# A change to a kernel

A Trainium2 kernel in Tile. Each change is traced through the code before it is run; then its result is given, and at the end why.

## The inputs

From the reference program:

~~~python
D_MODEL = 1024
BATCH = 1
SEQ = 1024
DEPTH = 1
D_MIX = D_MODEL
ATT_HEADS = 8
HEAD_DIM = 64
D_ATT = ATT_HEADS * HEAD_DIM
D_CONV = D_MIX - D_ATT
DILATED_PATTERNS = ((128, 1), (512, 4), (2048, 16))
ROPE_THETA = 500000.0
ROT_DIM = HEAD_DIM // 4
CONV_WIDTH = 31
N_MEM = 256
XATT_HEADS = 4
XATT_HEAD_DIM = D_MODEL // XATT_HEADS
D_FF = 4 * D_MODEL
D_IN = 3 * D_ATT + 2 * D_CONV
EPS = 1e-6
NEG_INF = -1e30
GRID_W = 64
N_ATT_HEADS = 8
ATT_HEAD_DIM = 64
D_ATT_2 = N_ATT_HEADS * ATT_HEAD_DIM
WIN_H_MAX = 8
WIN_W = 16
Q_BLOCK_W = 16
KV_BLOCK_W = Q_BLOCK_W + WIN_W
N_COL_BLOCKS = GRID_W // Q_BLOCK_W
D_REC = D_MODEL
N_REC_BLOCKS = 16
REC_BLOCK = D_REC // N_REC_BLOCKS
CONV_W = 4
LRU_C = 8.0
N_DIR = 2
D_FF_2 = 4 * D_MODEL
D_IN_2 = 3 * D_ATT_2 + 2 * D_REC + 2 * D_MODEL
SPLITS = [int(v) for v in np.cumsum([D_ATT_2, D_ATT_2, D_ATT_2, D_REC, D_REC, D_MODEL])]
_drawn_inputs = setup_inputs
def setup_inputs(seed=0):
    out = dict(first_inputs(seed))
    for name, value in second_inputs(seed + 1).items():
        if name != "x":
            out[name + "_2"] = value
    return out
def setup_inputs(seed=0):
    import zlib
    import numpy as np
    out = dict(_drawn_inputs(seed))
    spreads = {}
    factors = {'norm_mix_g': 4.801,
     'conv_ln_g': 3.589,
     'conv_ln_b': 3.203,
     'norm_x_g': 8.0,
     'norm_mem_g': 8.0,
     'norm_mlp_g': 7.876,
     'rpb_2': 56.895,
     'b_rg_a_2': 28.092,
     'b_rg_i_2': 8.0}
    for name, (base, spread) in spreads.items():
        noise = np.random.default_rng([zlib.crc32(name.encode()), seed]).standard_normal(out[name].shape)
        drawn = base * np.exp(spread * noise) if base else spread * noise
        out[name] = __import__('jax').numpy.asarray(drawn.astype(out[name].dtype))
    for name, factor in factors.items():
        out[name] = (out[name] * factor).astype(out[name].dtype)
    return out
~~~

## The kernel

This version passes the check below. Parts that the changes do not touch are left out, as marked.

~~~python
import math
from collections import deque
from contextlib import ExitStack
import concourse.bass as bass
import concourse.tile as tile
from concourse import mybir
from concourse.masks import make_identity
F32 = mybir.dt.float32
F32R = mybir.dt.float32r
I32 = mybir.dt.int32
BF16 = mybir.dt.bfloat16
AF = mybir.ActivationFunctionType
ALU = mybir.AluOpType
AX = mybir.AxisListType.X
PSUM = bass.MemoryType.PSUM
DRAM = bass.MemoryType.DRAM
P = 128
S = 1024
# ... lines 19 to 26 left out
class Builder:
    def __init__(self, tc, ctx, ins, out):
        self.tc, self.nc, self.i, self.out = tc, tc.nc, ins, out
# ... lines 30 to 36 left out
        self.ps2 = pool("ps2", bufs=2, space=PSUM)
# ... lines 38 to 41 left out
        self.wlo = None
        self.banks = 2
        self.added = {}
        self.bg = deque()
    def nm(self, s="t"):
        self.n += 1
        return f"{s}{self.n}"
    def layout(self, ff):
        self.stage.close()
# ... lines 51 to 63 stand in the diff
            self.rpool = pool("ffr", 2)
            self.wpool2 = pool("ffw1", 4)
            self.prpool = pool("ffp", 3)
        else:
            self.wpool = pool("wsp", NW)
            self.rpool = pool("raw", 2)
            self.wk = pool("wk", 3)
    def pr(self, name="pr"):
        return (self.prpool if self.ff else self.wk).tile([P, 384], F32, tag="pr", name=self.nm(name), bufs=3)
    def slot(self, i, shape=(P, 1024), dt=F32, name="sl"):
        return self.slots.tile(list(shape), dt, tag=f"s{i}", name=self.nm(name))
    def mm(self):
        self.nmm += 1
        tag = ("mm", "pv", "sc")[self.nmm % self.banks] if self.wide else "mm"
        return self.ps2.tile([P, 512], F32, tag=tag, name=self.nm("mm"))
    def pv(self):
        return self.ps2.tile([P, 512], F32, tag="pv", name=self.nm("pv"))
    def sc(self):
        return self.ps2.tile([P, 512], F32, tag="sc", name=self.nm("sc"))
    def tp(self):
        return self.ps2.tile([P, 512], F32, tag="tp", name=self.nm("tp"))
    def t2k(self, shape=(P, 512), dt=F32):
        return self.wk.tile(list(shape), dt, tag="t2k", name=self.nm("t2k"), bufs=12 if self.ff else 4)
    def ev(self, shape=(P, 512), dt=F32):
        return self.wk.tile(list(shape), dt, tag="ev", name=self.nm("ev"), bufs=2)
    def small(self, n=1, tag="s1", bufs=None):
        return self.sm.tile([P, n], F32, tag=f"{tag}_{n}", name=self.nm("sm"), bufs=bufs or (4 if n < 8 else 2))
    def pump(self, us, after=None):
        with ExitStack() if after is None else self.tc.issue_after(after.ins):
            while self.bg and us > 0:
                cost, fn = self.bg.popleft()
# ... lines 95 to 98 left out
    def split(self, hi, lo, src, scale=None, eng=None):
        nc = self.nc
        if scale is None:
            nc.scalar.activation(hi, src, AF.Copy)
            (eng or nc.vector).tensor_tensor(out=lo, in0=src, in1=fp(hi), op=ALU.subtract)
        else:
            nc.scalar.activation(hi, src, AF.Copy, scale=scale)
            nc.vector.scalar_tensor_tensor(
                out=lo, in0=src, scalar=scale, in1=fp(hi), op0=ALU.mult, op1=ALU.subtract
            )
    def wtile(self, shape, dt=F32R, name="w"):
        return self.wpool.tile(list(shape), dt, tag="w", name=self.nm(name))
    def w_s(self, *parts):
        tiles = []
        for hf in range(2):
            raw = self.rpool.tile([P, 4, 256], F32, tag="raw", name=self.nm("raw"))
# ... lines 115 to 123 left out
            self.split(hi, lo, raw, eng=self.wlo)
            tiles.append((hi, lo))
        def get(k, c0, c1):
            hi, lo = tiles[k // 4]
            return hi[:, k % 4, c0:c1], lo[:, k % 4, c0:c1]
        return get
    def w_t(self, w):
        raw = self.rpool.tile([P, 1024], F32, tag="raw", name=self.nm("raw"))
        self.wq.dma_start(out=raw, in_=w)
        hi, lo = self.wtile([P, 1024]), self.wtile([P, 1024])
        self.split(hi, lo, raw)
        return hi, lo
    def mm3(self, ps, pairs):
        nc = self.nc
        n = len(pairs)
        for i, ((sh, sl), (mh, ml)) in enumerate(pairs):
            nc.tensor.matmul(ps, sh, mh, start=(i == 0), stop=False)
            nc.tensor.matmul(ps, sh, ml, start=False, stop=False)
            self.last = nc.tensor.matmul(ps, sl, mh, start=False, stop=(i == n - 1))
    def halves(self, *slots, nk=KT, name="x"):
        n = nk // 2
        res = []
        for s in slots:
            hi = [self.slot(s[q], (P, 2, 512), F32R, name + "h") for q in range(n)]
            lo = [self.slot(s[n + q], (P, 2, 512), F32R, name + "l") for q in range(n)]
            res.append([(hi[k // 2][:, k % 2, :], lo[k // 2][:, k % 2, :]) for k in range(nk)])
        return res
    def gemm_s(self, w, c0, xT, evac, js=(0, 1)):
        nc = self.nc
        if not self.wide and len(js) > 1:
            for j in js:
                self.gemm_s(w, c0, xT, evac, (j,))
            return
        pj = {j: self.mm() for j in js}
        nk = len(xT[0])
        for k in range(nk):
            wh, wl = w(k, c0, c0 + P)
            for q in range(3):
                for j in js:
                    xh, xl = xT[j][k]
                    a, b = ((wh, xh), (wh, xl), (wl, xh))[q]
                    self.last = nc.tensor.matmul(pj[j], a, b, start=(k == 0 and q == 0), stop=(k == nk - 1 and q == 2))
        with self.tc.high_priority(offset=400):
            for j in js:
                evac(j, pj[j])
    def tok(self, xT, t):
        o = (t % 4) * P
        return [tuple(a[:, o : o + P] for a in x) for x in xT[t // 4]]
    def down(self, h, ts, chunk, ws, tok0=0, scale=None):
        part = lambda c, t: c[:, t * P - tok0 : t * P - tok0 + P] if not isinstance(c, list) else c[t // 4][:, t % 4 * P : t % 4 * P + P]
        for t in ts:
            for n in range(2):
                ps = self.mm()
                self.mm3(
                    ps,
                    [
                        ((part(ch, t), part(cl, t)), (wh[:, n * 512 : n * 512 + 512], wl[:, n * 512 : n * 512 + 512]))
                        for (ch, cl), (wh, wl) in zip(chunk, ws)
# ... lines 182 to 184 left out
                if scale is None:
                    self.added[t] = self.nc.vector.tensor_tensor(out=hs, in0=hs, in1=ps, op=ALU.add)
                else:
                    self.added[t] = self.nc.vector.scalar_tensor_tensor(
                        out=hs, in0=ps, scalar=scale[:, t : t + 1], in1=hs, op0=ALU.mult, op1=ALU.add
                    )
    def transposes(self, dst, srcs):
        for i, s in enumerate(srcs):
            self.nc.tensor.transpose(dst[:, i * P : (i + 1) * P], s, self.ident)
    def rsqrt(self, v, n=1):
        nc = self.nc
        r, t, hv = (self.small(8, f"rs{i}", bufs=4)[:, :n] for i in range(3))
        ts = lambda o, a, s1, s2, p0, p1: nc.vector.tensor_scalar(out=o, in0=a, scalar1=s1, scalar2=s2, op0=p0, op1=p1)
        tt = lambda o, a, q: nc.vector.tensor_tensor(out=o, in0=a, in1=q, op=ALU.mult)
# ... lines 199 to 201 left out
        for _ in range(3):
# ... lines 203 to 209 left out
    def mean_sq(self, out, src, junks=None):
        nc = self.nc
        for t, x in enumerate(src):
            junk = junks[t] if junks else self.t2k((P, 1024), BF16)
            nc.scalar.activation(junk, x, AF.Square, accum_out=out[:, t : t + 1])
        nc.vector.tensor_scalar(out=out, in0=out, scalar1=1.0 / D, scalar2=EPS, op0=ALU.mult, op1=ALU.add)
    def rms(self, src, junks=None):
        ms = self.small(8, "ms", bufs=4)[:, : len(src)]
        self.mean_sq(ms, src, junks)
        return self.rsqrt(ms, len(src))
    def to_T(self, srcs, g0, g, xT, ahead=400):
        o = (g0 % 4) * P
        with self.tc.high_priority(offset=ahead):
            for k in range(KT):
                ps = self.sc() if k % 2 else self.tp()
                self.transposes(ps, [y[:, k * P : (k + 1) * P] for y in srcs])
                hi, lo = xT[g0 // 4][k]
                self.split(hi[:, o : o + 256], lo[:, o : o + 256], ps[:, :256], scale=g[:, k : k + 1])
# ... lines 228 to 254 left out
        ps = self.tp()
# ... lines 256 to 313 left out
def mix_part(b):
# ... lines 315 to 329 left out
    xT = b.halves(range(0, 8), range(8, 16))
# ... lines 331 to 387 left out
    for p in range(4):
        w = b.w_s(w_in[:, p * P : p * P + P], w_in[:, 512 + p * P : 512 + p * P + P])
        for half in range(2):
# ... lines 391 to 402 left out
            tt = lambda o, a, c, op: nc.vector.tensor_tensor(out=o, in0=a, in1=c, op=op)
# ... lines 404 to 454 left out
    last = []
# ... lines 456 to 493 left out
def dilated_pair(b, p, masks, result):
# ... lines 495 to 511 left out
    for c in range(4):
        o = vA[c // 2][(c % 2) * 64 : (c % 2) * 64 + 64]
        for t0, n, l0 in ((0, 1, 0), (1, 6, 16), (7, 1, 192)):
            src = bass.AP(vap.tensor, vap.offset + (c * 256 + l0) * 512 + p * P, [[512, 64], [32 * 512, n], [1, P]])
# ... lines 516 to 521 left out
    def unit(hh, kind, t):
# ... lines 523 to 550 left out
        def values(pt, kb):
            if kb == 0 and t % 4 == 0:
                pvs[0] = b.pv().rearrange("p (u n) -> p u n", u=4)
            pv = pvs[0]
            nc.tensor.matmul(pv[:, t % 4, 0:96], pt[:, kb, :], vs[kb][:, vo : vo + 96], start=(kb == 0), stop=(kb == 1))
            if kb == 1 and t % 4 == 3:
                nc.scalar.copy(out=O[kind][:, t - 3 : t + 1, hh, :], in_=pv[:, :, f0 - vo : f0 - vo + 64])
        return scores, values
    attend(b, [unit(hh, kind, t) for hh in range(2) for kind in (1, 0) for t in range(8)], 2, lambda: b.pump(1.2))
    tt = lambda o, a, c, op: nc.vector.tensor_tensor(out=o, in0=a, in1=c, op=op)
# ... lines 561 to 569 left out
    tt(eA, M, nA, ALU.subtract)
    tt(eB, M, nB, ALU.subtract)
# ... lines 572 to 583 left out
    for kind, o_ in enumerate(O):
        wb = wc[:, kind * 16 : kind * 16 + 16].rearrange("p (h t) -> p t h", h=2).unsqueeze(3).broadcast_to([P, 8, 2, 64])
        tt(o_, o_, wb, ALU.mult)
    for j in range(2):
        at = b.t2k()
        ps = b.tp()
# ... lines 590 to 593 left out
        ps = b.tp()
# ... lines 595 to 597 left out
        result(p, j, lambda hi, lo: b.split(v3(hi), v3(lo), at.rearrange("p (c l) -> p l c", c=4)))
def softmax_probs(b, sc, msk, nm, den, n):
    pr = b.pr("pr")[:, :n]
    b.nc.vector.tensor_tensor_reduce(
        out=sc, in0=sc, in1=msk, scale=-1.0, scalar=3e38, op0=ALU.add, op1=ALU.min, accum_out=nm
    )
    b.nc.scalar.activation(pr, sc, AF.Exp, scale=-1.0, bias=nm, accum_out=den)
    return pr
def transposed(b, pr, nb, on_act):
# ... lines 607 to 610 left out
    pt = b.wk.tile([P, 3, P], F32, tag="pt", name=b.nm("pt"), bufs=3)[:, :nb, :]
    src = tp[:, : nb * P].rearrange("p (q n) -> p q n", q=nb)
    if on_act:
        b.nc.scalar.copy(out=pt, in_=src)
    else:
        b.nc.vector.tensor_copy(out=pt, in_=src)
# ... lines 617 to 633 left out
def cross_part(b, h):
    nc, i = b.nc, b.i
    b.banks = 2
    xT = b.halves(range(0, 8), range(8, 16))
    rr = b.rsqrt(b.raw_T(h, b.g_x, xT), NT)
    lru_consts(b)
    pend = None
    for hd in range(4):
# ... lines 642 to 648 left out
        def proj(j):
            xq[j] = tuple(b.slot(24 + (j * 2 + s), (P, 2, 512), F32R, "xq") for s in range(2))
            for m in range(2):
                b.gemm_s(
                    w, m * P, xT, lambda j_, ps: b.split(xq[j_][0][:, m, :], xq[j_][1][:, m, :], ps, scale=0.0625), js=(j,)
                )
                b.drain()
        def soft(j):
            qh, ql = xq[j]
            pTs = [b.tp() for _ in range(2)]
            for t4 in range(4):
# ... lines 660 to 662 left out
                nm, den, rd = b.small(1, "nm"), b.small(1, "den"), b.small(1, "rd")
                r = rr[:, 4 * j + t4 : 4 * j + t4 + 1]
                nc.vector.tensor_reduce(out=nm, in_=sc[:, :256], axis=AX, op=ALU.max, negate=True)
                nc.vector.tensor_tensor(out=nm, in0=nm, in1=r, op=ALU.mult)
                pr = b.pr("pr")[:, :256]
                nc.scalar.activation(pr, sc[:, :256], AF.Exp, scale=r, bias=nm, accum_out=den)
# ... lines 669 to 673 left out
            for kb in range(2):
                hi, lo = b.t2k(dt=F32R), b.t2k(dt=F32R)
                b.split(hi, lo, pTs[kb])
                pT.append((hi, lo))
            return pT
        def values(pT):
            oh, ol = (b.slot(28 + s, (P, 2, 512), F32R, "xo") for s in range(2))
            for m in range(2):
                ps = b.mm()
                b.mm3(ps, [((xv[:, kb, 0, m * P : m * P + P], xv[:, kb, 1, m * P : m * P + P]), pT[kb]) for kb in range(2)])
                b.split(oh[:, m, :], ol[:, m, :], ps)
            return [(oh[:, m, :], ol[:, m, :]) for m in range(2)]
        proj(0)
        p0 = soft(0)
# ... lines 688 to 691 left out
        o0 = values(p0)
        p1 = soft(1)
        b.down(h, range(4), o0, wo, tok0=0)
        pend = (values(p1), wo)
    b.down(h, range(4, 8), *pend, tok0=512)
def ff_part(b, h, g, w_up, w_down, side=()):
    b.layout("up")
    hid = b.dram.tile([32, P, S], F32, name=b.nm("hid_d"))
    h_d = b.dram.tile([S, D], F32, name=b.nm("h_d"))
    ff_up(b, h, g, w_up, hid, h_d, side)
    b.layout("down")
    return ff_down(b, h_d, hid, w_down)
def ff_up(b, h, g, w_up, hid, h_d, side):
# ... lines 705 to 710 stand in the diff
            b.wq.dma_start(
                out=raw[k],
                in_=w_up[k * 512 : (k + 1) * 512, c * 256 : (c + 1) * 256].rearrange("(k p) n -> p k n", p=P),
# ... lines 714 to 724 stand in the diff
        part(5, s1)
        tt(blk(1, 0), blk(0, 0), blk(1, 0), ALU.subtract)
        tt(s1, s1, blk(0, 0), ALU.subtract)
        part(6, s1)
        tt(blk(0, 1), blk(0, 1), s1, ALU.subtract)
        part(3, blk(0, 1))
        part(7, blk(1, 0))
# ... lines 732 to 744 stand in the diff
            if t % 2 == 0:
                ys = [b.slot(12 + t + q, name="xn") for q in range(2)]
                r = b.rms(h[t : t + 2], ys)
            y = ys[t % 2]
            nc.vector.tensor_scalar(out=y, in0=h[t], scalar1=r[:, t % 2 : t % 2 + 1], scalar2=None, op0=ALU.mult)
            nc.gpsimd.dma_start(out=h_d[t * P : (t + 1) * P, :], in_=h[t])
            out.append(y)
        return out
    def turned(xn, k, at):
        r = b.slot(at, (P, 2, 512), name="r")
        for n in range(2):
# ... lines 756 to 758 left out
            nc.scalar.activation(r[:, n], ps, AF.Copy, scale=g[:, kk : kk + 1])
        return r[:, 0], r[:, 1]
    r1 = []
    with b.tc.high_priority(offset=400):
        xn = normed(0)
        for k in range(4):
            r1.append(turned(xn, k, 8 + k))
            xpart(1, k, r1[k][0])
            xpart(2, k, r1[k][1])
# ... lines 768 to 799 stand in the diff
        if opens:
            banks[c, bank] = b.ps2.tile([P, 512], F32, tag={"a": "mm", "b": "pv", "c": "sc"}[bank], name=b.nm("ff"))
        ps = banks[c, bank]
        wh, wl = W[c][i]
        for k in range(4):
            xh, xl = X[i][k]
            for q, (l, r) in enumerate(((wh, xh), (wh, xl), (wl, xh))):
                b.last = nc.tensor.matmul(
                    ps, l[:, k, :], r, start=(opens and k == 0 and q == 0), stop=(k == 3 and q == 2), skip_group_check=True
                )
        with b.tc.high_priority(offset=400):
            if i == 1:
                sums[c, 1] = b.t2k()
                nc.scalar.copy(out=sums[c, 1], in_=ps)
                return
            if i in (5, 6):
# ... lines 816 to 845 stand in the diff
def ff_down(b, h_d, hid, w_down):
    nc = b.nc
    C = 16
    tt = lambda o, x, y, op: nc.vector.tensor_tensor(out=o, in0=x, in1=y, op=op)
    lsrc = lambda i, k, c: hid[2 * c + k, :, i * 512 : (i + 1) * 512]
    rsrc = lambda k, n, c: w_down[(2 * c + k) * P : (2 * c + k + 1) * P, n * 512 : (n + 1) * 512]
    def kept(tile):
        ts = [tile(q) for q in range(C // 2)]
        return [ts[c // 2][:, c % 2, :] for c in range(C)]
    slot = lambda i: b.slot(i, (P, 2, 512), name="keep")
    A = kept(slot)
    B = kept(lambda q: slot(8 + q))
    Z = kept(lambda q: slot(24 + q) if q < 7 else b.keeps[8])
    Y = kept(lambda q: b.keeps[q])
# ... lines 860 to 862 left out
    def dma(dst, src):
        with ExitStack() if state["dma"] is None else b.tc.issue_after(state["dma"].ins):
            state["dma"] = nc.sync.dma_start(out=dst, in_=src)
    def stream(key, src):
        flow[key] = b.xpool.tile([P, 512], F32, tag="x", name=b.nm("x"))
        dma(flow[key], src)
# ... lines 869 to 872 left out
    sub, add = ALU.subtract, ALU.add
    prods = [
        dict(s1=[(0, lambda c: lsrc(0, 0, c))], keep=[(A, lambda c: rsrc(0, 0, c))], left=0, right=A,
             to=((0, 0), (0, 1), (1, 0), (1, 1))),
        dict(keep=[(B, lambda c: lsrc(1, 0, c)), (Z, lambda c: lsrc(1, 1, c)), (Y, lambda c: rsrc(0, 1, c))],
             sums=[(Z, B, Z, add), (A, Y, A, sub)], left=Z, right=A, to=((0, 1), (1, 1))),
        dict(s0=[(1, lambda c: lsrc(0, 0, c)), (2, lambda c: rsrc(1, 1, c))],
             sums=[(B, 1, B, sub), (Y, 2, Y, sub)], left=B, right=Y, to=((1, 0), (1, 1))),
        dict(s0=[(3, lambda c: lsrc(0, 0, c))], keep=[(B, lambda c: rsrc(1, 1, c))],
             sums=[(Z, Z, 3, sub), (A, B, A, sub)], left=Z, right=A, to=((0, 1), (1, 0), (1, 1))),
        dict(keep=[(Y, lambda c: lsrc(0, 1, c))], sums=[(Z, Y, Z, sub)], left=Z, right=B, to=((0, 1),)),
        dict(keep=[(Z, lambda c: rsrc(1, 0, c))], left=Y, right=Z, to=((0, 0),)),
        dict(s1=[(4, lambda c: lsrc(1, 1, c))], sums=[(A, Z, A, sub)], left=4, right=A, to=((1, 0),)),
# ... lines 886 to 889 left out
    def loads(n, what):
        if n < len(steps):
            p, c = steps[n]
            for key, src in p.get(what, ()):
                if what == "keep":
                    dma(key[c], src(c))
                else:
                    stream((key, c), src(c))
    def sums(n):
        if n < len(steps):
            p, c = steps[n]
            for o, x, y, op in p.get("sums", ()):
                tt(at(o, c), at(x, c), at(y, c), op)
    def divide(n):
        if n < len(steps):
            p, c = steps[n]
            res = []
            for s, (x, pool) in enumerate(((p["left"], b.wpool), (p["right"], b.rpool))):
                if n >= len(steps) - LAST:
                    t = last_parts[2 * (len(steps) - 1 - n) + s]
                else:
                    t = pool.tile([P, 2, 512], F32R, tag="part", name=b.nm("part"))
                b.split(t[:, 0], t[:, 1], at(x, c))
                res.append((t[:, 0], t[:, 1]))
# ... lines 914 to 917 left out
    for n in range(-KEEP, len(steps)):
        loads(n + FLOW1, "s1") if n + FLOW1 >= 0 else None
        loads(n + FLOW, "s0") if n + FLOW >= 0 else None
        loads(n + KEEP, "keep") if n + KEEP >= 0 else None
        if 0 <= n < 16:
            residual(n)
        if n + SUM >= 0:
            sums(n + SUM)
        if n >= 0:
            for _ in range(-(-len(pend) // (C - n % C))):
                pend.popleft()()
        if 0 <= n + PART < len(steps) - LAST:
            divide(n + PART)
        if len(steps) - LAST <= n + LAST < len(steps):
# ... lines 932 to 938 stand in the diff
            continue
        p, c = steps[n]
        if c == 0:
            ps = [
                b.ps2.tile([P, 512], F32, tag=(("mm", "tp"), ("sc", "pv"))[n // C % 2][q % 2], name=b.nm("fd")) for q in range(4)
            ]
        def products(n, q, c):
            (lh, ll), (rh, rl) = parts[n]
            sl = slice(q * P, (q + 1) * P)
            for x, (l, r) in enumerate(((lh, rh), (lh, rl), (ll, rh))):
                last = nc.tensor.matmul(ps[q], l[:, sl], r, start=(c == 0 and x == 0), stop=(c == C - 1 and x == 2))
            return last
        if n < len(steps) - LAST:
            with b.tc.issue_after(b.last.ins):
                for q in range(4):
                    last = products(n, q, c)
            b.last = last
        elif n == len(steps) - LAST:
            for q in range(4):
                with b.tc.issue_after(b.last.ins):
                    for m in range(n, len(steps)):
                        last = products(m, q, steps[m][1])
                b.last = last
# ... lines 962 to 967 left out
    b.late = {4 + q: add for q, add in enumerate(pend)}
    return h
def finish(b, t, after):
    if t in b.late:
        with b.tc.high_priority(offset=400), b.tc.issue_after(after.ins):
# ... lines 973 to 975 left out
def final_norm(b, h, g, out):
    nc = b.nc
    last = None
    for t in range(NT):
        finish(b, t, last)
# ... lines 981 to 990 left out
        for n in range(2):
            sl = slice(n * 512, n * 512 + 512)
            last = nc.vector.scalar_tensor_tensor(
# ... lines 994 to 996 left out
def bias_tables(b):
# ... lines 998 to 1002 left out
    pairs = [(n, half, 2 * q) for n in range(3) for half in range(2) for q in range(4)]
# ... lines 1004 to 1012 left out
    def load(k):
        n, half, head = pairs[k]
        if head == 0:
            state["m", k // 4] = b.pr()
            nc.gpsimd.dma_start(out=state["m", k // 4], in_=i["c_maskN"][:, n, half])
        o = rap.offset + head * 544 + 32 - 8 * n + (128 if half else 0)
        state[k] = b.slot(22 + k % 2, (P, 2, 384), name="bt")
        nc.gpsimd.dma_start(out=state[k], in_=bass.AP(rap.tensor, o, [[8 * 544, P], [544, 2], [1, 384]]))
    def add(k):
# ... lines 1022 to 1028 stand in the diff
            if 0 <= q < len(pairs):
                add(q)
    def ahead(k):
        for q in (2 * k, 2 * k + 1):
            if q < len(pairs):
                load(q)
    return [(lambda: None, table)] + [(lambda k=k: step(k), lambda k=k: ahead(k)) for k in range(13)]
def lru_consts(b):
    nc, i, c = b.nc, b.i, b.cpool
# ... lines 1038 to 1043 left out
    ts = lambda o, a, s1, s2, p0, p1: nc.vector.tensor_scalar(out=o, in0=a, scalar1=s1, scalar2=s2, op0=p0, op1=p1)
    tt = lambda o, a, q, op: nc.vector.tensor_tensor(out=o, in0=a, in1=q, op=op)
# ... lines 1046 to 1073 left out
def block2(b, h):
    nc, i = b.nc, b.i
    tt = lambda o, a, q, op: nc.vector.tensor_tensor(out=o, in0=a, in1=q, op=op)
    stt = lambda o, a, s, q, p0, p1: nc.vector.scalar_tensor_tensor(out=o, in0=a, scalar=s, in1=q, op0=p0, op1=p1)
# ... lines 1078 to 1080 left out
    xT = b.halves(range(0, 8))
    last = None
    for g0 in range(0, NT, 4):
        ys = []
        v, rr = (b.small(8, n) for n in ("bv", "br"))
        for q in range(4):
            t = g0 + q
            finish(b, t, last)
            junk = b.t2k((P, 1024), BF16)
            nc.scalar.activation(junk, h[t], AF.Square, accum_out=v[:, q : q + 1])
            last = tt(h[t], h[t], gf, ALU.mult)
            junk = b.t2k((P, 1024), BF16)
# ... lines 1093 to 1095 left out
        r1 = b.rsqrt(v0, 4)
        tt(rr, r1, r1, ALU.mult)
        tt(rr, rr, v1, ALU.mult)
        nc.vector.tensor_scalar(out=v1, in0=rr, scalar1=1.0 / D, scalar2=EPS, op0=ALU.mult, op1=ALU.add)
        tt(rr, b.rsqrt(v1, 4), r1, ALU.mult)
        for q in range(4):
            t = g0 + q
            y = b.slot(12 + t if t < 4 else 22 + t, name="xn")
            last = nc.vector.tensor_scalar(out=y, in0=h[t], scalar1=rr[:, q : q + 1], scalar2=None, op0=ALU.mult)
            nc.scalar.activation(h[t], h[t], AF.Copy, scale=r1[:, q : q + 1])
            nc.scalar.dma_start(out=b.x1_d[t * P : (t + 1) * P, :], in_=h[t])
# ... lines 1107 to 1113 stand in the diff
    b.wlo = nc.gpsimd
    w_in = i["w_in_2"][0]
    b.v2_d = b.dram.tile([S, 512], F32, name="v2_d")
    b.qk2_d = b.dram.tile([4, 4, P, S], F32, name="qk2_d")
    b.th_d = b.dram.tile([16, P, S], F32, name="th_d")
    b.rec_d = b.dram.tile([2, 4, P, 2, 512], F32, name="rec_d")
    b.na_d = b.dram.tile([2, 2, 2, P, 2, 512], F32, name="na_d")
    b.pa_d = b.dram.tile([8, P, S], F32, name="pa_d")
    def v_chunk(n):
# ... lines 1123 to 1125 left out
        for t in range(NT):
            ps = b.mm()
            b.mm3(ps[:, :256], [(x, w(k, 0, 256)) for k, x in enumerate(b.tok(xT, t))])
            st = b.pr("st")[:, :256]
            with b.tc.high_priority(offset=400):
                tt(st, ps[:, :256], bv, ALU.add)
            nc.sync.dma_start(out=b.v2_d[t * P : (t + 1) * P, n * 256 : n * 256 + 256], in_=st)
    def qk_chunk(p):
        w = b.w_s(w_in[:, p * P : p * P + P], w_in[:, 512 + p * P : 512 + p * P + P])
        for isk in range(2):
            def ev(j, ps, isk=isk):
                y, hi, lo = b.t2k(), b.t2k(dt=F32R), b.t2k(dt=F32R)
                if isk:
                    nc.scalar.activation(y, ps, AF.Identity, bias=b.b_in[:, 4 + p : 5 + p])
                else:
                    nc.scalar.activation(
                        y.rearrange("p (n r c) -> p r n c", n=4, r=8), ps.rearrange("p (r n c) -> p r n c", r=8, n=4),
                        AF.Identity, bias=b.bin_q[:, p : p + 1], scale=0.125,
                    )
                b.split(hi, lo, y)
                for s, a in enumerate((hi, lo)):
                    nc.sync.dma_start(out=b.qk2_d[p, 2 * isk + s, :, j * 512 : j * 512 + 512], in_=fp(a))
            b.gemm_s(w, isk * P, xT, ev)
    def gate_chunk(q):
        w = b.w_s(w_in[:, 3584 + q * 256 : 3584 + q * 256 + 256])
        for mm in range(2):
            m = 2 * q + mm
            def ev(j, ps, m=m):
                th = b.ev()
                nc.scalar.activation(th, ps, AF.Tanh, scale=0.5, bias=b.bin_h[:, 28 + m : 29 + m])
                nc.scalar.dma_start(out=b.th_d[m, :, j * 512 : j * 512 + 512], in_=th)
            b.gemm_s(w, mm * P, xT, ev)
    GC = math.sqrt(2.0 / math.pi)
    gy, u, done = {}, {}, set()
    def until(step):
        while step not in done:
            b.bg.popleft()[1]()
    ws = {}
    def y_chunk(q, js=(0, 1)):
        if js[0] == 0:
            ws["y", q] = b.w_s(w_in[:, 2560 + q * 256 : 2560 + q * 256 + 256])
        for mm in range(2):
            m = 2 * q + mm
# ... lines 1169 to 1172 left out
            def ev(j, ps, m=m):
                y, y2 = b.t2k(), b.t2k()
# ... lines 1175 to 1180 left out
                nc.scalar.activation(y2, y2, AF.Tanh, scale=GC)
                stt(o, y2, 1.0, y, ALU.add, ALU.mult)
            b.gemm_s(ws["y", q], mm * P, xT, ev, js)
    def u_chunk(q, js=(0, 1)):
        if js[0] == 0:
            ws["u", q] = b.w_s(w_in[:, 1536 + q * 256 : 1536 + q * 256 + 256])
        for mm in range(2):
            m = 2 * q + mm
            if js[0] == 0:
                if m >= 2:
                    until(("conv", m - 2))
                u[m] = b.slot(16 + mm, name="u")
            def ev(j, ps, m=m):
                nc.scalar.activation(u[m][:, j * 512 : j * 512 + 512], ps, AF.Identity, bias=b.b_in[:, 12 + m : 13 + m])
            b.gemm_s(ws["u", q], mm * P, xT, ev, js)
            if js[-1] == 1:
                lru_ops(m)
    def lru_ops(m):
        st = {}
        def conv():
            uc = st["uc"] = b.slot(18 + m % 2, name="uc")
            wc = lambda j: b.conv_w2[:, j * 8 + m : j * 8 + m + 1]
            nc.scalar.activation(uc, u[m], AF.Identity, scale=wc(2), bias=b.conv_b2[:, m : m + 1])
            for j in (1, 0, 3):
                d = j - 2
                lo, hi = max(0, -d), S - max(0, d)
                stt(uc[:, lo:hi], u[m][:, lo + d : hi + d], wc(j), uc[:, lo:hi], ALU.mult, ALU.add)
            uh, ul = st["u"] = b.wtile([P, 1024]), b.wtile([P, 1024])
            b.split(uh, ul, uc)
            raw = b.rpool.tile([P, 4, P], F32, tag="raw", name=b.nm("raw"))
            nc.gpsimd.memset(raw, 0.0)
            for g, n in enumerate(("w_rg_a_2", "w_rg_i_2")):
# ... lines 1213 to 1217 left out
            wh, wl = st["w"] = b.wtile([P, 4, P]), b.wtile([P, 4, P])
            b.split(wh, wl, raw)
        def gates():
            (uh, ul), (wh, wl) = st["u"], st["w"]
            st["A"], st["C"] = {}, {}
            for dr in range(2):
                st["A"][dr] = b.slot(20 + dr, name="lruA")
                st["C"][dr] = b.slot(22 + dr, name="lruC")
                for g, (dst, bias) in enumerate(((st["A"][dr], b.ba_h), (st["C"][dr], b.bi_h))):
                    x = 2 * g + dr
                    for j in range(2):
                        ps = b.mm()
                        sl = slice(j * 512, j * 512 + 512)
                        b.mm3(ps, [((wh[:, x, :], wl[:, x, :]), (uh[:, sl], ul[:, sl]))])
                        nc.scalar.activation(dst[:, sl], ps, AF.Tanh, scale=0.5, bias=bias[:, dr * 8 + m : dr * 8 + m + 1])
            done.add(("conv", m))
        def chain(dr):
            A, C = st["A"][dr], st["C"][dr]
            B = b.slot((28, 30)[dr], name="lruB")
# ... lines 1237 to 1239 left out
            nc.scalar.activation(B, A, AF.Tanh, scale=sp2, bias=sp2)
            nc.scalar.activation(A, A, AF.Exp, scale=sp4n, bias=sp4n)
            nc.vector.tensor_scalar(out=B, in0=B, scalar1=0.0, scalar2=None, op0=ALU.max)
            nc.vector.tensor_scalar(out=A, in0=A, scalar1=0.5, scalar2=0.5, op0=ALU.mult, op1=ALU.add)
            stt(E, B, 1.0, A, ALU.add, ALU.mult)
            stt(E, E, 2.0, A, ALU.subtract, ALU.mult)
            nc.scalar.activation(A, B, AF.Sqrt)
            stt(C, C, 1.0, st["uc"], ALU.add, ALU.mult)
            tt(C, C, E, ALU.mult)
            stt(B, B, 1.0, E, ALU.subtract, ALU.mult)
# ... lines 1250 to 1252 left out
            else:
                view = lambda t: bass.AP(t.tensor, t.offset + S - 1, [list(t.ap[0]), [-1, S]])
            nc.vector.tensor_tensor_scan(
                out=view(A), data0=view(B), data1=view(C), initial=0.0, op0=ALU.mult, op1=ALU.subtract
            )
        def rec():
            A = st["A"]
            tt(A[0], A[0], A[1], ALU.add)
            for j in range(2):
                sl = slice(j * 512, j * 512 + 512)
                r = b.t2k()
                stt(r, A[0][:, sl], 0.5, gy[m][:, sl], ALU.mult, ALU.mult)
                nc.sync.dma_start(out=b.rec_d[j, m // 2, :, m % 2, :], in_=r)
            done.add(("rec", m))
        b.bg.append((4, conv))
        b.bg.append((4, gates))
        b.bg.append((11, lambda: chain(0)))
        b.bg.append((11, lambda: chain(1)))
# ... lines 1271 to 1299 left out
def nbhd_part(b):
    nc, i = b.nc, b.i
    tt = lambda o, a, q, op: nc.vector.tensor_tensor(out=o, in0=a, in1=q, op=op)
# ... lines 1303 to 1305 left out
    for p in range(4):
        V = [b.slot(22 + q, (P, 2, 4, P), name="nV") for q in range(2)]
        for n in range(4):
            for r in range(4):
                src = bass.AP(vap.tensor, vap.offset + (r * 64 + cols[n]) * 512 + p * P, [[512, 32], [4 * 64 * 512, 4], [1, P]])
# ... lines 1311 to 1328 left out
        def unit(hh, half, n, V=V, O=O, pvs=pvs, heads=heads):
# ... lines 1330 to 1342 left out
            def values(pt, kb):
                if kb == 0 and n == 0:
                    pvs[0] = b.pv().rearrange("p (u n) -> p u n", u=4)
                pv = pvs[0]
# ... lines 1347 to 1361 left out
        for half in range(2):
            ps = b.tp()
            b.transposes(ps, [O[:, half * 4 + n].rearrange("p h d -> p (h d)") for n in range(4)])
            src = ps.rearrange("p (n r c) -> p r n c", n=4, r=8)
# ... lines 1366 to 1380 left out
def natt_part(b):
    nc, i = b.nc, b.i
    att = load_halves(b, (24, 25, 26, 27), (28, 29, 22, 23), 4, b.na_d, "na")
    for q in range(4):
        raw = b.rpool.tile([P, 4, 256], F32, tag="raw", name=b.nm("raw"))
        b.wq.dma_start(out=raw, in_=i["w_att_o_2"][0, :, q * 256 : q * 256 + 256].rearrange("(k p) n -> p k n", p=P))
        wh, wl = b.wtile([P, 4, 256]), b.wtile([P, 4, 256])
        b.split(wh, wl, raw)
        w = lambda k, c0, c1: (wh[:, k, c0:c1], wl[:, k, c0:c1])
        for mm in range(2):
# ... lines 1391 to 1414 left out
        for mm in range(2):
# ... lines 1416 to 1438 left out
def build(tc, ins, out, stop=None):
# ... lines 1440 to 1519 left out
~~~

## The check

Each version is built for the chip and then run in the instruction-level simulator with its race detector on. The run must end, and the outputs must be finite and agree with the reference within bounds. A version can fail by a data race, a semaphore race, a deadlock, NaN or inf, wrong values, a read of memory that it has not written, or a refusal by the build. The simulator fills memory that was never written with NaN and refuses most reads of bytes that still belong to an earlier tile. Tile gives a tile its slot at its first write; tiles of one tag take their slots in the order in which the code first writes them, while other ready work may be reordered; a deadlock over slots is found when the kernel is built.

## Change 1, to the kernel above

~~~diff
--- before.py
+++ after.py
@@ -51,13 +51,11 @@
         pool = lambda name, bufs: self.stage.enter_context(self.tc.tile_pool(name=name, bufs=bufs, reuse_waits="tile"))
         self.ff = ff
         if ff == "down":
-            self.kpool = [pool("ffd0", 1)]
-            self.keeps = [self.kpool[0].tile([P, 2, 512], F32, tag=f"k{q}", name=self.nm("keep")) for q in range(2)]
+            self.kpool = pool("ffd", 1)
+            self.keeps = [self.kpool.tile([P, 2, 512], F32, tag=f"k{q}", name=self.nm("keep")) for q in range(9)]
+            self.rpool = pool("ffr", 3)
+            self.xpool = pool("ffx", 8)
             self.wpool = pool("ffw", 3)
-            self.xpool = pool("ffx", 8)
-            self.rpool = pool("ffr", 3)
-            self.kpool.append(pool("ffd1", 1))
-            self.keeps += [self.kpool[1].tile([P, 2, 512], F32, tag=f"k{q}", name=self.nm("keep")) for q in range(2, 9)]
         elif ff:
             self.wk = pool("ffk", 12)
             self.wpool = pool("ffw0", 6)
@@ -705,6 +703,8 @@
     nc = b.nc
     side = deque(side)
     tt = lambda o, x, y, op: nc.vector.tensor_tensor(out=o, in0=x, in1=y, op=op)
+    stt = lambda o, x, c, y, p0, p1: nc.vector.scalar_tensor_tensor(out=o, in0=x, scalar=c, in1=y, op0=p0, op1=p1)
+    PLAIN = 2
     def weights(c):
         raw = [b.rpool.tile([P, 4, 256], F32, tag="raw", name=b.nm("wr")) for _ in range(2)]
         for k in range(2):
@@ -714,11 +714,16 @@
             )
         blk = lambda f, k: raw[k][:, :, f * P : (f + 1) * P]
         L = {}
-        def part(i, src):
-            t = (b.wpool2 if i in (1, 2, 5) else b.wpool).tile([P, 2, 4, P], F32R, tag="w", name=b.nm("w"))
+        def part(i, src, pool=None):
+            t = (pool or (b.wpool2 if i in (1, 2, 5) else b.wpool)).tile([P, 2, 4, P], F32R, tag="w", name=b.nm("w"))
             b.split(t[:, 0], t[:, 1], src)
             L[i] = t[:, 0], t[:, 1]
-        s1 = b.t2k((P, 4, P)) if c else b.slot(30, (P, 4, P), name="s")
+        if c < PLAIN:
+            for k in range(2):
+                for f in range(2):
+                    part((f, k), blk(f, k), (b.wpool2, b.wpool)[c])
+            return L
+        s1 = b.t2k((P, 4, P))
         part(1, blk(0, 0))
         part(2, blk(0, 1))
         tt(s1, blk(1, 0), blk(1, 1), ALU.add)
@@ -732,13 +737,17 @@
         part(4, blk(1, 1))
         return L
     W = {0: weights(0)}
-    r2at = (28, 29, 30, 20)
-    tags = {1: range(0, 4), 2: range(4, 8), 3: range(8, 12), 5: range(12, 16), 6: range(24, 28), 7: range(16, 20), 4: r2at}
+    tags = {
+        1: range(0, 4), 2: range(4, 8), 3: range(24, 28), 4: range(8, 12), 5: range(12, 16), 6: (28, 29, 30, 20),
+        7: range(16, 20), "r12": range(12, 16),
+    }
     X = {i: [None] * 4 for i in tags}
+    def xout(i, k):
+        t = b.slot(tags[i][k], (P, 2, 512), F32R, "x")
+        X[i][k] = t[:, 0], t[:, 1]
+        return X[i][k]
     def xpart(i, k, src):
-        t = b.slot(tags[i][k], (P, 2, 512), F32R, "x")
-        b.split(t[:, 0], t[:, 1], src)
-        X[i][k] = t[:, 0], t[:, 1]
+        b.split(*xout(i, k), src)
     def normed(t0):
         out = []
         for t in range(t0, t0 + 4):
@@ -768,32 +777,56 @@
     def second():
         with b.tc.high_priority(offset=400):
             xn = normed(4)
-            pairs = [b.slot(21 + q, (P, 2, 512), name="t") for q in range(2)]
-            t1 = [pairs[k // 2][:, k % 2] for k in range(4)]
-            t23 = []
+            pair = lambda q: b.slot(q, (P, 2, 512), name="t")
+            t1 = [t[:, q] for t in (pair(21), pair(22)) for q in range(2)]
+            t23 = pair(23)
+            t2 = [t23[:, 0], t23[:, 1], b.t2k(), b.t2k()]
             for k in range(4):
                 gs = [g[:, k + 4 * n : k + 4 * n + 1] for n in range(2)]
                 ps = b.tp(), b.sc()
                 for n in range(2):
                     b.transposes(ps[n], [y[:, (k + 4 * n) * P : (k + 4 * n + 1) * P] for y in xn])
-                t23.append(b.slot(r2at[k], (P, 2, 512), name="t"))
-                t2 = t23[k][:, 0]
-                nc.vector.scalar_tensor_tensor(out=t1[k], in0=ps[0], scalar=gs[0], in1=r1[k][0], op0=ALU.mult, op1=ALU.subtract)
-                nc.vector.scalar_tensor_tensor(out=t2, in0=ps[1], scalar=gs[1], in1=t1[k], op0=ALU.mult, op1=ALU.subtract)
-                nc.scalar.activation(t23[k][:, 1], ps[1], AF.Copy, scale=gs[1])
+                for n, i in enumerate(("r12", 3)):
+                    b.split(*xout(i, k), ps[n], scale=gs[n])
+                stt(t1[k], ps[0], gs[0], r1[k][0], ALU.mult, ALU.subtract)
+                stt(t2[k], ps[1], gs[1], t1[k], ALU.mult, ALU.subtract)
+        return t1, t2
+    def third(t1, t2):
+        with b.tc.high_priority(offset=200):
+            for k in range(4):
                 xpart(5, k, t1[k])
             for k in range(4):
-                xpart(6, k, t23[k][:, 0])
+                xpart(6, k, t2[k])
             for k in range(4):
-                tt(t1[k], t23[k][:, 0], r1[k][0], ALU.subtract)
+                tt(t1[k], t2[k], r1[k][0], ALU.subtract)
                 xpart(7, k, t1[k])
             for k in range(4):
-                tt(t1[k], r1[k][1], t23[k][:, 0], ALU.subtract)
+                tt(t2[k], r1[k][1], t2[k], ALU.subtract)
             for k in range(4):
-                xpart(3, k, t23[k][:, 1])
-            for k in range(4):
-                xpart(4, k, t1[k])
+                xpart(4, k, t2[k])
     banks, sums, stored = {}, {}, []
+    def send(c, f, j, o):
+        stored.append(nc.gpsimd.dma_start(out=hid[2 * c + f, :, j * 512 : (j + 1) * 512], in_=o))
+    def square(c, f, j, ps):
+        o = b.t2k()
+        nc.scalar.activation(o, ps, AF.Relu)
+        last = tt(o, o, o, ALU.mult)
+        send(c, f, j, o)
+        return last
+    def plain(c, j, ks, ps):
+        for k in ks:
+            x = X[((1, 2), ("r12", 3))[j][k]]
+            for f in range(2):
+                wh, wl = W[c][f, k]
+                for q in range(4):
+                    xh, xl = x[q]
+                    for n, (l, r) in enumerate(((wh, xh), (wh, xl), (wl, xh))):
+                        b.last = nc.tensor.matmul(
+                            ps[f], l[:, q, :], r, start=(k == 0 and q == 0 and n == 0), stop=(k == 1 and q == 3 and n == 2)
+                        )
+                if k == 1:
+                    with b.tc.high_priority(offset=400):
+                        square(c, f, j, ps[f])
     def product(c, i):
         bank = {1: "a", 2: "a", 5: "b", 3: "b", 6: "c", 7: "c", 4: "c"}[i]
         opens = i in (1, 5, 6)
@@ -816,30 +849,38 @@
                 sums[c, i] = b.t2k()
                 tt(sums[c, i], ps, sums[c, 1], ALU.add)
                 return
+            f, j = {2: (0, 0), 3: (0, 1), 7: (1, 1), 4: (1, 0)}[i]
+            if i == 2:
+                return square(c, f, j, ps)
             o = b.t2k()
-            if i == 2:
-                nc.scalar.activation(o, ps, AF.Relu)
-                tt(o, o, o, ALU.mult)
-            else:
-                tt(o, ps, sums[c, {3: 6, 7: 5, 4: 1}[i]], ALU.add)
-                nc.vector.scalar_tensor_tensor(out=o, in0=o, scalar=0.0, in1=o, op0=ALU.max, op1=ALU.mult)
-            f, j = {2: (0, 0), 3: (0, 1), 7: (1, 1), 4: (1, 0)}[i]
-            stored.append(nc.gpsimd.dma_start(out=hid[2 * c + f, :, j * 512 : (j + 1) * 512], in_=o))
+            tt(o, ps, sums[c, {3: 6, 7: 5, 4: 1}[i]], ALU.add)
+            last = stt(o, o, 0.0, o, ALU.max, ALU.mult)
+            send(c, f, j, o)
+            return last
     W[1] = weights(1)
-    order = [(c, i) for i in (1, 2, 5, 6, 7, 3) for c in (0, 1)] + [(0, 4)]
-    for c in range(2, 15):
+    pair = lambda: [b.ps2.tile([P, 512], F32, tag=t, name=b.nm("ff")) for t in ("mm", "pv")]
+    for c in range(PLAIN):
+        plain(c, 0, (0, 1), pair())
+    t1, t2 = second()
+    ps = [pair() for _ in range(PLAIN)]
+    for k in range(2):
+        for c in range(PLAIN):
+            plain(c, 1, (k,), ps[c])
+    third(t1, t2)
+    order = [(PLAIN, i) for i in (1, 2, 5, 6, 7, 3)]
+    for c in range(PLAIN + 1, 15):
         order += [(c, 1), (c - 1, 4)] + [(c, i) for i in (5, 6, 2, 3, 7)]
     order += [(15, 1), (14, 4), (15, 2)] + [(15, i) for i in (5, 6, 3, 7, 4)]
     work = None
-    for n, (c, i) in enumerate(order):
-        if n == 4:
-            second()
-        if i == 1 and 1 <= c < 15:
-            W[c + 1] = W.get(c + 1) or weights(c + 1)
-            work = side.popleft() if side else None
-        product(c, i)
-        if work and i in (4, 3):
-            with b.tc.issue_after(stored[-1].ins):
+    W[PLAIN] = weights(PLAIN)
+    for c, i in order:
+        if i == 1 and c < 15:
+            W[c + 1] = weights(c + 1)
+            if side:
+                work = side.popleft()
+        last = product(c, i)
+        if work and i in (2, 3):
+            with b.tc.issue_after(stored[-1].ins), b.tc.issue_after(last.ins):
                 work[i == 3]()
             if i == 3:
                 work = None
@@ -932,7 +973,7 @@
             if not last_parts:
                 last_parts += [b.slot(q, (P, 2, 512), F32R, "part") for q in (24, 25, 30)]
                 last_parts += [
-                    b.kpool[q > 1].tile([P, 2, 512], F32R, tag=f"k{q}", name=b.nm("part")) for q in (0, 1, 8)
+                    b.kpool.tile([P, 2, 512], F32R, tag=f"k{q}", name=b.nm("part")) for q in (0, 1, 8)
                 ]
             divide(n + LAST)
         if n < 0:
@@ -1022,7 +1063,7 @@
         n, half, head = pairs[k]
         t, m = state.pop(k), state["m", k // 4]
         for x in range(2):
-            nc.gpsimd.tensor_tensor(out=t[:, x], in0=t[:, x], in1=m, op=ALU.add)
+            nc.vector.tensor_tensor(out=t[:, x], in0=t[:, x], in1=m, op=ALU.add)
             nc.gpsimd.dma_start(out=b.bias_d[head + x, n, :, half], in_=t[:, x])
     def step(k):
         for q in (2 * k - 2, 2 * k - 1):
@@ -1107,7 +1148,8 @@
             ys.append(y)
         for g in (g0, g0 + 2):
             if g < 4:
-                b.to_T(ys[g : g + 2], g, b.g_ln1, xT)
+                with b.tc.issue_after(b.last.ins):
+                    b.to_T(ys[g : g + 2], g, b.g_ln1, xT)
             else:
                 b.bg.append((0, lambda ys=ys[g - 4 : g - 2], g=g: b.to_T(ys, g, b.g_ln1, xT, 100)))
     xT += b.halves(range(8, 16))
~~~

### Trace

1. Hunks in order.
- `layout("down")`: `kpool` becomes one pool `ffd` with tags k0..k8, and the pool order becomes ffd, ffr, ffx, ffw.
- `ff_up` head: adds `stt` and `PLAIN = 2`.
- `weights`: chunks c<2 get four plain parts, from wpool2 (c=0) or wpool (c=1). `s1` always comes from tag t2k.
- `tags`: X3 at 24..27, X4 at 8..11, X6 at 28,29,30,20, and a new "r12" at 12..15. `xout` is new.
- `second`/`third`: the transposes and differences are split, and t2[2], t2[3] come from t2k.
- `send`, `square`, `plain` are new, with PSUM tags mm and pv.
- `product`, `order` and the main loop change, including when `side` is popped and when `work` runs.
- `ff_down`: the k-tag lookup follows the single pool.
- `bias_tables.add`: the add moves from gpsimd to vector.
- `block2`: `to_T` is placed under `issue_after(b.last.ins)`.

2. Down layout. The same tiles exist: 9 keeps, 3 `ffr`, 8 `ffx`, 3 `ffw`. The total does not grow. `last_parts` uses `self.kpool` with tags k0, k1, k8, all of which live in that pool. Closed.

3. Plain weights. Does L cover what `plain` reads? `part((f, k), blk(f, k), ...)` fills (0,0),(1,0),(0,1),(1,1), and `W[c][f, k]` reads exactly those. wpool2 has 4 buffers and W[0] takes 4. wpool has 6 and W[1] takes 4. W[2] wants 3 of wpool2 and 4 of wpool. Its earlier readers, all the `plain` calls, are traced before `weights(PLAIN)`, so its waits point backward. W[3] takes one free wpool2 slot, and its part 2 waits for a W[2] release after product (2,1), which needs nothing of W[3]. In wpool it takes two free slots, then waits for releases by (2,6) and (2,7). No cycle is visible.

4. X slots. xn of `normed(0)` sits in 12..15 and is consumed by `turned`; r12 then takes 12..15. r12 is read by `plain(c, 1, (k,), ...)`, and X5 takes 12..15 only in `third`, traced later. `r1` sits in 8..11. `third` reads `r1[k][0]` in the X7 loop and `r1[k][1]` in the next loop, and only then does `xpart(4, k, t2[k])` write 8..11. X7 takes 16..19 after the xn of `normed(4)` is transposed. X6 takes 28, 29, 30 and 20; the former `s1` in 30 is gone. t1 and t23 use 21, 22, 23. Closed by these orders.

5. Arithmetic of the differences. t1 = r21 - r11 (token half 1 minus half 0) and t2 = r22 - t1. X7 = t2 - r11 and X4 = r12 - t2, with the same signs as the removed code. X3 is split directly from `ps[1]` scaled by gs[1], which the old code copied first. Closed.

6. `plain` PSUM. For j=0: `start=(k == 0 and q == 0 and n == 0)`, 24 matmuls per bank, stop at k=1,q=3,n=2. For j=1 `ps = [pair() for _ in range(PLAIN)]` takes two mm and two pv banks. The k=0 calls for c=0,1 open four separate banks and the k=1 calls continue them. The Trainium skill's PSUM page says `first_mm` clears only its own bank across the written quadrants, so no open group loses its bits. `second` uses tp and sc, so banks stay disjoint.

7. t2k, 12 buffers. First-write order: four outputs of j=0, t2[2], t2[3], four outputs of j=1, then s1 of W[2]. With all still held that is 11. `square` outputs are released by their DMAs, and t2 is released by `third`. s1 of W[3] needs its raw tile, which needs W[2] split, which needs only `plain`. It closes without a loop.

8. Coverage of `hid`. Chunks 0 and 1 have all (f, j) from `plain`. Chunk 2 has (1,2,5,6,7,3), then (2,4) at c=3. Chunks 3..14 likewise, (14,4) comes in the tail, and 15 is complete. All 32 rows are written.

9. `side`. How many entries are consumed? `bias_tables` returns `[(lambda: None, table)] + [... for k in range(13)]`, 14 entries. The old loop popped under `i == 1 and 1 <= c < 15`, c = 1..14, 14 pops. The new one pops under `i == 1 and c < 15`. The order starts at (2,1), then (3,1)..(14,1); (15,1) is excluded. That is 13 pops.

10. By trips. c=2 pops entry 0: work[0] at (2,2) does nothing, and (2,3) runs `table`. c=3 pops k=0: `step(0)` has q=-2,-1 and adds nothing; `ahead(0)` loads 0 and 1. A middle trip c=8 pops k=5: adds 8, 9, loads 10, 11. The last, c=14, pops k=11: `step(11)` adds 20, 21, and `ahead(11)` loads 22, 23. Entry k=12, whose `step(12)` adds q = 22 and 23, stays in the deque.

11. Does anything drain it afterwards? `side = deque(side)` is local, the loop ends with `work = None`, and the next line is `def ff_down`. `pairs` has 3*2*4 = 24 entries, so 22 and 23 are real: n=2, half=1, heads 4 and 6. `nc.gpsimd.dma_start(out=b.bias_d[head + x, n, :, half], ...)` is the printed writer, so `bias_d[4..7, 2, :, 1]` gets no data. The call in `build` and the reads of `bias_d` in `nbhd_part` are left out. The old count of 14 pops matches the 14 entries exactly, and `unit` there runs over heads and halves, which this table serves.

12. Remaining places. The vector add reads t and m, both in SBUF, fp32, legal. In the loop, `last` is defined for i=2 (`square`) and i=3 (`stt`), the only cases that use it. In `block2`, `b.last` is an earlier PE matmul and the new edge binds only later PE transposes, so no cycle shows.

13. Weighing. The arithmetic, slots and banks hold up. The lost fourteenth entry is certain on every schedule: the last two head pairs of the bias table are loaded but never stored, and the neighbourhood attention would fetch never-written DRAM bytes. Those are NaN in the simulator, so a NaN report is the nearby alternative, but the root and first event is the read of unwritten memory. The forecast is failure by that read.

Verdict before the run: it reads memory that it has not written, or goes out of bounds (chance of passing: 9 in 100).

### Result

The version produced NaN or inf.

~~~text
NonfiniteError: bias_d_8478 has 49152 nan elements, 50%
~~~

## Trying a fix

Steps 9 to 11 found it: 49152 = 128 × 384 is one `half` in `bias_d`, and 50% is the missing half 1. The repair must supply a fourteenth pop; c = 15 has the needed i = 1, 2 and 3, so only `weights` needs the bound.

~~~diff
--- before.py
+++ after.py
@@ -875,6 +875,7 @@
     W[PLAIN] = weights(PLAIN)
     for c, i in order:
-        if i == 1 and c < 15:
-            W[c + 1] = weights(c + 1)
+        if i == 1:
+            if c < 15:
+                W[c + 1] = weights(c + 1)
             if side:
                 work = side.popleft()
~~~

The trips c = 2..15 now pop 14 entries. The last one stores pairs 22 and 23 at (15, 2), and its `ahead(12)` loads nothing because 24 and 25 are past the end. No tile is added; the last mask and slots 22 and 23 are only held a little longer, close to `layout("down")`. The remaining risk is a value error or race that the NaN hid in the second half of the kernel. Chance of passing: 88 in 100.

The patched version passed the check.

The run confirms that fourteen pops fill the table and that the rest of change 1 passes with it, in the simulator only, as the patched version was not run on a chip. The patch cures the fault and keeps every part of the change. It gives up the old finish one chunk earlier: the last stores now fall in chunk 15, close to `layout("down")`. One pop before the loop would be another place. No hunk was tested alone.

## Why change 1 failed

The rule that decides the case is in the code: the side list runs only as far as the loop pops it, and nothing drains the rest. Before the change the order began at c = 0, and the bound `1 <= c < 15` gave one pop for each entry. The new order begins at `PLAIN`, and the bound kept its upper end.

A chip would be harmed too: those table entries would hold whatever the DRAM held before, so the attention biases of heads 4 to 7 at n = 2, half 1 would be arbitrary (not run).

The trace in hindsight. The cause was right, but the forecast kind of failure was not. Steps 9 to 11 decided it, and recounted, these hold.

Step 13 is false where it says "The forecast is failure by that read", and so is the verdict that repeats it. The NaN report that step 13 set aside as "the nearby alternative" is what came.

Step 11 rested on left-out readers in `nbhd_part`, and the lines that allocate `bias_d` are left out too. The message confirms that `bias_d` is read or checked with unwritten elements. Its 49152 elements at 50% fit one block of 2 × 128 × 384, that is both halves of one head at one `n`. They are not half of the whole table: pairs 22 and 23 leave half 1 unwritten for four heads at n = 2, which is 4 × 49152 elements. The patched version differs only by the pop at c = 15 and passes. That settles, for the simulator, the doubts over slots, banks and `t2k` in steps 3, 4, 6 and 7.

To carry over. When a loop that also drains a list of side jobs gets a new start, end or pop condition, count its pops against the length of the list and name what the last entry would have written. Where the missing write is to a DRAM tile that is read as float, expect this simulator to report NaN, as it did here.
